# A change to a kernel

A Trainium2 kernel in Tile. Each change is traced through the code before it is run; then its result is given, and at the end why.

## The inputs

From the reference program:

~~~python
D_MODEL = 1024
BATCH = 1
SEQ = 2048
DEPTH = 1
DEC_BATCH = 1
DEC_SEQ = 64
PAST_LEN = 1024
CHUNK = 64
N_META = 16
EPS = 1e-6
F32 = jnp.float32
SSD_HEADS = 8
SSD_HEAD_DIM = 64
SSD_INNER = SSD_HEADS * SSD_HEAD_DIM
SSD_GROUPS = 2
SSD_STATE = 128
SSD_CONV = 4
SSD_CONV_DIM = SSD_INNER + 2 * SSD_GROUPS * SSD_STATE
SSD_IN = SSD_INNER + SSD_CONV_DIM + SSD_HEADS
RW_HEADS = 8
RW_HEAD_DIM = 64
RW_DIM = RW_HEADS * RW_HEAD_DIM
RW_DECAY_LORA = 64
RW_A_LORA = 64
RW_GATE_LORA = 128
RW_IN = 3 * RW_DIM + RW_DECAY_LORA + RW_A_LORA + RW_GATE_LORA
RW_GN_EPS = 64e-5
HG_HEADS = 4
HG_KEY = 128
HG_VAL = 128
HG_KDIM = HG_HEADS * HG_KEY
HG_VDIM = HG_HEADS * HG_VAL
HG_IN = 2 * HG_KDIM + 2 * HG_VDIM
D_MIX = SSD_INNER + RW_DIM + HG_VDIM
N_IN = SSD_IN + RW_IN + HG_IN
D_FF = -(-8 * D_MODEL // (3 * 256)) * 256
EXP_CLAMP = 60.0
kernel_name = 'hymba_ssd_rwkv7_hgrn2_stream_step'
~~~

The reference program's inputs, by name, type and shape:

~~~text
x_prompt: float32 [1, 2048, 1024]
x_sample: float32 [1, 64, 1024]
state_ssm: float32 [1, 1, 8, 64, 128]
state_conv: float32 [1, 1, 3, 1024]
state_rwkv: float32 [1, 1, 8, 64, 64]
state_shift: float32 [1, 1, 1792]
state_hgrn: float32 [1, 1, 4, 128, 128]
meta_tokens: float32 [16, 1024]
norm1_w: float32 [1, 1024]
w_in: float32 [1, 1024, 5384]
conv_w: float32 [1, 4, 1024]
conv_b: float32 [1, 1024]
dt_bias: float32 [1, 8]
a_log: float32 [1, 8]
d_skip: float32 [1, 8]
ssd_norm_w: float32 [1, 512]
rw_mu: float32 [1, 1792]
rw_w0: float32 [1, 512]
rw_w2: float32 [1, 64, 512]
rw_a0: float32 [1, 512]
rw_a2: float32 [1, 64, 512]
rw_g2: float32 [1, 128, 512]
rw_kk: float32 [1, 512]
rw_ka: float32 [1, 512]
rw_rk: float32 [1, 512]
rw_lnx_w: float32 [1, 512]
rw_lnx_b: float32 [1, 512]
hg_lb_logits: float32 [1, 512]
hg_norm_w: float32 [1, 512]
w_out: float32 [1, 1536, 1024]
norm2_w: float32 [1, 1024]
w_gate: float32 [1, 1024, 2816]
w_up: float32 [1, 1024, 2816]
w_down: float32 [1, 2816, 1024]
final_norm_w: float32 [1024]
~~~

## The kernel

This version passes the check below. Parts that the changes do not touch are left out, as marked.

~~~python
import math
from contextlib import ExitStack
import numpy as np
import concourse.bass as bass
import concourse.tile as tile
from concourse import mybir
F32 = mybir.dt.float32
F32R = mybir.dt.float32r
BF16 = mybir.dt.bfloat16
U8 = mybir.dt.uint8
AF = mybir.ActivationFunctionType
ALU = mybir.AluOpType
PSUM = bass.MemoryType.PSUM
DRAM = bass.MemoryType.DRAM
MUL, ADD, SUB, MAX, MIN = ALU.mult, ALU.add, ALU.subtract, ALU.max, ALU.min
P = 128
D = 1024
KD = D // P
DFF = 2816
NFF = DFF // P
NT = 17
LEN = [80] + [128] * 16
CHUNKS = [[0, 1, 2], [3, 4, 5], [6, 7, 8], [9, 10, 11], [12, 13, 14], [15, 16]]
BLOCKS = [[0, 1], [2, 3], [4, 5]]
EARLY = [[0, 1, 2], [3, 4, 5], [6, 7, 8]]
LATE = [[9, 10, 11, 12], [13, 14, 15, 16]]
SUPER = EARLY + LATE
GB, SB_ = 2, 3
RB, WB = 4, 5
HEAD = 4
SWITCH = 14
HALF = 12
EPS = 1e-6
CDEC = math.exp(-0.5)
CF = 2
GKS = 1
GLO = 3
URB = 6
RWX, HSX, HSD = 1.05, 1.0, 6.0
COL = 1 / 2360
AHEAD = 4
KOUT = [8, 9, 10, 11, 0, 1, 2, 3, 4, 5, 6, 7]
DB, UB = 1, 5
DSTEP = (-1, 2, 6, 9)
FW = 4
CW = 384
Z0, XBC0, DT0, RW0, HG0 = 0, 512, 1536, 1544, 3336
_CV = {}
# ... lines 49 to 56 left out
NCV = _n
NCB = 24
def _bc(ap, dim, n):
    u = ap.unsqueeze(dim)
    shape = list(u.shape)
    shape[dim] = n
    return u.broadcast_to(shape)
def body(tc, A, O, blocks=None, supers=None, dbg=None):
    nc = tc.nc
    V, S, G, T = nc.vector, nc.scalar, nc.gpsimd, nc.tensor
# ... lines 67 to 70 left out
    def pool(st, name, bufs=1, **kw):
        return st.enter_context(tc.tile_pool(name=name, bufs=bufs, **kw))
    cst = pool(es, "cst")
    dram = pool(es, "scr", space=DRAM)
    uid = [0]
    def mk(p, shape, dt=F32, tag=None, bufs=None):
        uid[0] += 1
        kw = {} if bufs is None else {"bufs": bufs}
        return p.tile(list(shape), dt, tag=tag, name=f"{tag}_{uid[0]}", **kw)
    def const(name, shape, dt=F32):
        return cst.tile(list(shape), dt, tag=name, name=name)
    def cload(name, shape, src=None):
        t = const(name, shape)
        nc.sync.dma_start(t, A[name] if src is None else src)
        return t
    def mm(out, lhsT, rhs, start, stop):
        T.matmul(out, lhsT, rhs, start=start, stop=stop)
    flat = lambda ap: ap.rearrange("p a b -> p (a b)")
    by = lambda ap, n: ap.rearrange("p (a b) -> p a b", b=n)
    h64 = lambda ap: by(ap, 64)
    ring = pool(es, "ring")
    gps = pool(es, "gps", space=PSUM)
    stA = ExitStack()
    mx = pool(stA, "mx", side="right")
    mps = pool(stA, "mps", space=PSUM)
    dtp = pool(stA, "dtp", side="right")
    dst = mk(dtp, [P, CW], tag="dst", bufs=1)
    stG = ExitStack()
    gp = pool(stG, "gp")
    def x_rows(t):
        if t == 0:
            return [(A["x_sample"], 0, 64), (A["meta"], 64, 16)]
        return [(A["x_prompt"][(t - 1) * P:t * P, :], 0, P)]
    def fetch(tiles):
        xs = []
        for t in tiles:
            xt = mk(gp, [P, D], tag="x", bufs=3)
            for src, r0, n in x_rows(t):
                nc.sync.dma_start(xt[r0:r0 + n], src)
            xs.append(xt)
        return xs
    def norm_rows(p, name, tag="nw"):
        w = mk(p, [P, D], tag=tag, bufs=1)
        nc.sync.dma_start(w, A[name].partition_broadcast(P))
        return w
    x0 = fetch(CHUNKS[sbs[0][0]][:1])
    nw1 = norm_rows(gp, "norm1")
    ident = cload("ident", [P, P])
    cv = cload("cvec", [P, NCV])
    cb = cload("cbc", [P, NCB], A["cbc"].partition_broadcast(P))
    c = lambda n: cv[:, _CV[n][0]:_CV[n][1]]
    b4 = lambda ap: _bc(ap, 2, P)
    half = const("half", [P, 8])
    G.memset(half, -0.5)
    epsk = const("epsk", [P, 1])
    G.memset(epsk, 1e-12)
    rmask = const("rmask", [P, 8, 64], BF16)
    G.memset(rmask, 1.0)
    G.memset(rmask[:, :, 0:1], 0.0)
    Pt = const("Pt", [P, 8, 65])
    G.memset(Pt[:, :, 0:1], 1.0)
    TT = const("TT", [P, 8, P])
    G.memset(TT, 0.0)
    carry, scarry = const("carry", [P, 14]), const("scarry", [P, 14])
    ccarry, sccarry = const("ccarry", [P, 8, 3]), const("sccarry", [P, 8, 3])
    lb, oml, tmp4, mx4 = (const(n, [P, 4]) for n in ("lb", "oml", "tmp4", "mx4"))
    V.tensor_copy(mx4, c("lbl"))
    V.tensor_tensor(tmp4, c("lbl"), mx4, SUB)
    S.activation(tmp4, tmp4, AF.Exp)
    V.reciprocal(mx4, tmp4)
    V.tensor_tensor(tmp4, tmp4, mx4, MUL)
    V.tensor_tensor(lb, tmp4, tmp4, SUB)
    V.tensor_scalar(oml, lb, -1.0, 1.0, MUL, ADD)
    nea = const("nea", [P, 8])
    S.activation(nea, cb[:, 8:16], AF.Exp)
    V.tensor_scalar(nea, nea, -1.0, None, MUL)
    omu = const("omu", [P, 14])
    V.tensor_scalar(omu, c("mu"), -1.0, 1.0, MUL, ADD)
    cwh = const("cwh", [P, 40])
    V.tensor_scalar(cwh, cv[:, _CV["convw"][0]:_CV["convb"][1]], 0.5, None, MUL)
    kah = const("kah", [P, 4])
    V.tensor_scalar(kah, c("ka"), 0.5, None, MUL)
    wab = const("wab", [P, 8])
    V.tensor_scalar(wab, c("wa0"), 0.5, None, MUL)
    hgwh = const("hgwh", [P, 4])
    V.tensor_scalar(hgwh, c("hgw"), 0.5, None, MUL)
    NG = {"rw": 14, "hg": 20, "ss": 12}
    scr = {(g, ci): dram.tile([P, len(CHUNKS[ci]), n, P], F32, tag=f"{g}{ci}", name=f"{g}{ci}")
           for g, n in NG.items() for ci in range(len(CHUNKS))}
    cscr = [dram.tile([len(ts), 8, P], F32, tag=f"cu{ci}", name=f"cu{ci}") for ci, ts in enumerate(CHUNKS)]
    yscr = [[dram.tile([P, 4, P], F32, tag=f"y{k}_{t}", name=f"y{k}_{t}") for t in range(NT)] for k in range(3)]
    where = {t: (ci, j) for ci, ts in enumerate(CHUNKS) for j, t in enumerate(ts)}
    gbank = lambda: mk(gps, [P, 512], tag="g", bufs=4)
    units = [0]
    split = {}
    def load_unit(src):
        key = str(src)
        wt = mk(ring, [P, 2, 512], F32, tag="w", bufs=WB)
        hi, lo = wt[:, 0].bitcast(F32R), wt[:, 1].bitcast(F32R)
        if key in split:
            nc.sync.dma_start(wt, split[key])
            return hi, lo
        raw = mk(ring, [P, 512], tag="raw", bufs=RB)
        nc.sync.dma_start(raw, src)
        S.activation(hi, raw, AF.Copy)
        units[0] += 1
        (G if units[0] % 4 < GLO else V).tensor_tensor(lo, raw, wt[:, 0], SUB)
        d = split[key] = dram.tile([P, 2, 512], F32, tag=f"w{units[0]}", name=f"w{units[0]}")
        nc.sync.dma_start(d, wt)
        return hi, lo
    def inv_rms(p, ss, n, w, mult, eps):
        V.tensor_scalar(ss[:n], ss[:n], mult, eps, MUL, ADD)
        rs = mk(p, [P, w], tag=f"rs{w}", bufs=2)
        G.tensor_tensor(rs[:n], ss[:n], half[:n, 0:w], ALU.pow)
        return rs
    def rms_scaled(p, xt, n, wbc, hs, dump=None):
        ss = mk(p, [P, 1], tag="ss", bufs=2)
# ... lines 188 to 195 left out
        for k4 in range(2):
            cs = slice(k4 * 512, k4 * 512 + 512)
            V.scalar_tensor_tensor(hs[k4][:n], xt[:n, cs], rs[:n], wbc[:n, cs], MUL, MUL)
    def transposed(h, k4, n, hi, lo, col, bank):
        pt = by(bank(), P)
        for k in range(4):
            T.transpose(pt[:, k, :n], h[:n, k * P:(k + 1) * P], ident[:n, :n])
        ho, lw = (x[:, 4 * k4:4 * k4 + 4, col:col + n] for x in (hi, lo))
        S.activation(ho, pt[:, :, :n], AF.Copy)
        V.tensor_tensor(lw, pt[:, :, :n], ho.bitcast(F32), SUB)
    def gemm_cm(w, hTs):
        banks = [gbank() for _ in hTs]
        for k0 in range(0, KD, 4):
            hi, lo = load_unit(w[:, k0 * P:(k0 + 4) * P])
            for ps, ((hhi, hlo), n) in zip(banks, hTs):
                for k in range(k0, k0 + 4):
                    wh, wl = (x[:, (k - k0) * P:(k - k0 + 1) * P] for x in (hi, lo))
                    mm(ps[:, :n], wh, hhi[:, k, :n], k == 0, False)
                    mm(ps[:, :n], wh, hlo[:, k, :n], False, False)
                    mm(ps[:, :n], wl, hhi[:, k, :n], False, k == KD - 1)
                yield 12 * n * COL
        return banks
    def gemm_tm(w, hT, tiles):
        banks = [gbank() for _ in tiles]
        for k in range(KD):
            wh, wl = load_unit(w[k * P:(k + 1) * P, :])
            for ps, (o, n) in zip(banks, tiles):
                a, l = (x[:, k, o:o + n] for x in hT)
                mm(ps[:n], a, wh, k == 0, False)
                mm(ps[:n], a, wl, False, False)
                mm(ps[:n], l, wh, False, k == KD - 1)
            yield 3 * len(tiles) * 512 * COL
        return banks
# ... lines 229 to 242 left out
    class Chunk:
        def __init__(self, ci):
            self.ci, self.tiles = ci, CHUNKS[ci]
            self.lens = [LEN[t] for t in self.tiles]
            self.N = sum(self.lens)
            self.nt = len(self.tiles)
            self.offs = [sum(self.lens[:i]) for i in range(self.nt)]
            self.first = self.tiles[0] == 0
        def fetch(self):
            self.x = fetch(self.tiles)
        def load(self):
            hi, lo = self.hT = [mk(gp, [P, KD, CW], F32R, tag=tag, bufs=2) for tag in ("hhi", "hlo")]
            hs = [(xt[:, :512], xt[:, 512:]) for xt in self.x]
            for j, n in enumerate(self.lens):
                o = self.offs[j]
                rms_scaled(gp, self.x[j], n, nw1, hs[j], hi[:n, :, o:o + P])
                yield 0.0
                for k4 in range(2):
                    transposed(hs[j][k4], k4, n, hi, lo, o, gbank)
                    yield 0.5
        def store(self, g, ct, st):
            d = scr[g, self.ci]
            if self.first:
                nc.sync.dma_start(d[:, 0, ct, 0:80], st[:, 0:80])
                nc.sync.dma_start(d[:, 1:, ct, :], by(st[:, 80:self.N], P))
            else:
                nc.sync.dma_start(d[:, :, ct, :], by(st[:, :self.N], P))
        def stage(self):
            return mk(gp, [P, CW], tag="stage", bufs=SB_)
        def rw(self, ct, ps):
            N = self.N
# ... lines 274 to 293 left out
        def hg(self, ct, ps):
            N = self.N
# ... lines 296 to 311 left out
        def rows(self, g, s0, w, fn):
            banks = yield from gemm_tm(w, self.hT, list(zip(self.offs, self.lens)))
            for j, (n, ps) in enumerate(zip(self.lens, banks)):
                for hf in range(2):
                    st = self.stage()[:, :256]
                    if n < P:
                        G.memset(st[64:], 0.0)
                    fn(st[:n], ps[:n, 256 * hf:256 * hf + 256])
                    nc.sync.dma_start(scr[g, self.ci][:, j, s0 + 2 * hf:s0 + 2 * hf + 2, :], by(st, P))
        def v(self):
            return self.rows("hg", 8, A["w_v"], lambda st, ps: S.activation(st, ps, AF.Copy))
        def z(self):
            def gate(st, ps):
                S.activation(st, ps, AF.Tanh, scale=0.5)
                V.scalar_tensor_tensor(st, st, 1.0, ps, ADD, MUL)
            return self.rows("ss", 8, A["w_z"], gate)
        def xb(self, ct, ps):
            N = self.N
            raw = mk(gp, [P, CW + 8], tag="graw", bufs=GB)
            if self.first:
                M = N + 3
# ... lines 333 to 337 left out
            else:
                M = N
# ... lines 340 to 357 left out
        def dt(self, ps):
# ... lines 359 to 384 left out
            V.tensor_tensor(u2, u, u, MUL)
            V.tensor_scalar(pl, u2, 1.0 / 15.0, None, MUL)
            for k in (13, 11, 9, 7, 5, 3):
                V.scalar_tensor_tensor(pl, pl, 1.0 / k, u2, ADD, MUL)
            V.scalar_tensor_tensor(pl, pl, 1.0, u, ADD, MUL)
            V.tensor_scalar(dx, dx, 0.0, None, MAX)
            res = mk(dtp, [P, 2, 3, 8], tag="dt", bufs=4)
            V.scalar_tensor_tensor(res[:, 0, :nt], pl, 2.0, dx, MUL, ADD)
            if self.first:
                V.tensor_scalar(res[:, 0, 0], res[:, 0, 0], c("vmask"), None, MUL)
            la = res[:, 1]
            V.tensor_tensor(la[:, :nt], res[:, 0, :nt], _bc(nea, 1, nt), MUL)
            j0 = 1 if self.first else 0
            yield
            p1 = gbank()[:, 0:72].rearrange("p (a j h) -> p a j h", a=3, h=8)
            mm(flat(p1[:, 0, j0:nt]), triu, flat(la[:, j0:nt]), True, True)
            mm(flat(p1[:, 1, j0:nt]), ones, flat(la[:, j0:nt]), True, True)
            if self.first:
                mm(p1[:, 0, 0], triu0, la[:, 0], True, True)
                mm(p1[:, 1, 0], blk1, la[:, 0], True, True)
                mm(p1[:, 2, 0], ones[0:64, :], la[0:64, 0], True, True)
            cu = mk(dtp, [P, 3, 8], tag="cu", bufs=4)
            ex = mk(dtp, [P, 3, 3, 8], tag="ex", bufs=4)
# ... lines 408 to 426 left out
    def g1(cis, fn, w, cts, after=None):
        for ct in cts:
            banks = yield from gemm_cm(w[ct], [(chunk[ci].hT, chunk[ci].N) for ci in cis])
            for ci, ps in zip(cis, banks):
                getattr(chunk[ci], fn)(ct, ps)
            if after:
                after(ct)
    CB_ = 2
    cbank = lambda: mk(mps, [P, 512], tag="c", bufs=CB_)
    hbank = lambda: mk(mps, [P, 512], tag="h", bufs=1)
    ur = lambda: mk(mx, [P, 512], tag="ur", bufs=URB)
    us = lambda: mk(mx, [P, 512], tag="us", bufs=UB)
    b4k = lambda: mk(mx, [P, 1024], tag="b4k", bufs=3)
    def head_sums(x, y, s):
        V.tensor_tensor(s, x, y, MUL)
        hi, lo = ur().bitcast(F32R), ur().bitcast(F32R)
        S.activation(hi, s, AF.Copy)
        V.tensor_tensor(lo, s, hi.bitcast(F32), SUB)
        yield 2.0
        ps = cbank()
        mm(ps, blk1r, hi, True, False)
        mm(ps, blk1r, lo, False, True)
        return ps
    def rw_mixer(t):
        ci, j = where[t]
        n = LEN[t]
        rin = mk(mx, [P, 14, P], tag="rin", bufs=1)
        if t == 0:
            G.memset(rin[:, :, 80:], 0.0)
        nc.sync.dma_start(rin[:, :, :n], scr["rw", ci][:, j, :, :n])
        yield 8.0
        rv, kv, vt = rin[:, 0:4], rin[:, 4:8], rin[:, 8:12]
        S.activation(rin[0:64, 12], rin[0:64, 12], AF.Tanh)
        sg = mk(mx, [P, P], tag="sg", bufs=1)
        S.activation(sg, rin[:, 13], AF.Tanh, scale=0.5)
        V.tensor_scalar(sg, sg, 0.5, 0.5, MUL, ADD)
        yield 1.0
        pw, pa = cbank(), cbank()
        for p in range(4):
            for r, o in ((slice(0, 64), pw), (slice(64, 128), pa)):
                mm(o[:, p * P:(p + 1) * P], wa2[r, p * P:(p + 1) * P], rin[r, 12], True, True)
        cum = ur()
        for p in range(4):
            S.activation(by(cum, P)[:, p], by(pw, P)[:, p], AF.Tanh, scale=0.5, bias=wab[:, p:p + 1])
        V.tensor_scalar(cum, cum, 0.5, 0.5, MUL, ADD)
        if t == 0:
            G.memset(by(cum, P)[:, :, 80:], 0.0)
        a = by(ur(), P)
        for p in range(4):
            S.activation(a[:, p], by(pa, P)[:, p], AF.Tanh, scale=0.5, bias=wab[:, 4 + p:5 + p])
        yield 2.5
        V.tensor_tensor_scan(cum, flat(rmask), cum, 0.0, MUL, ADD)
        S.activation(Pt[:, :, 1:65], h64(cum), AF.Exp, scale=-CDEC)
        S.activation(cum, cum, AF.Exp, scale=CDEC)
        yield 1.0
        pi = h64(cum)
        kk = by(ur(), P)
        V.tensor_tensor(kk, kv, b4(c("kk")), MUL)
        kp = by(ur(), P)
        pss = yield from head_sums(flat(kk), flat(kk), flat(kp))
        S.activation(flat(kp), pss, AF.Ln, bias=epsk)
        S.activation(flat(kp), flat(kp), AF.Exp, scale=-0.5)
        yield 1.5
        V.tensor_tensor(kk, kk, kp, MUL)
        V.scalar_tensor_tensor(kp, a, -1.0, b4(kah), ADD, MUL)
        V.scalar_tensor_tensor(kp, kp, 1.0, kv, ADD, MUL)
        bv = mk(mx, [P, 4, P], tag="bv", bufs=1)
        V.tensor_tensor(bv, rv, b4(c("rk")), MUL)
        psb = yield from head_sums(flat(bv), flat(kp), flat(bv))
        V.tensor_tensor(bv, by(psb, P), vt, MUL)
        V.tensor_tensor(bv, bv, b4(c("lnb")), ADD)
        yield 1.5
        ptv = Pt.rearrange("p (a c) q -> p a c q", c=2)
        v5 = lambda ap: ap.rearrange("p a (c q) -> p a c q", q=64)
        V.tensor_tensor(v5(rv), v5(rv), ptv[:, :, :, 1:65], MUL)
        V.scalar_tensor_tensor(v5(kv), v5(kk), -1.0, ptv[:, :, :, 0:64], MUL, MUL)
        V.scalar_tensor_tensor(kk, a, 1.0, kk, ADD, MUL)
        BK = b4k().rearrange("p (a b c) -> p a b c", b=2, c=64)
        V.scalar_tensor_tensor(BK[:, :, 0, :], h64(flat(kk)), 0.5, pi, MUL, MUL)
        V.tensor_tensor(BK[:, :, 1, :], h64(flat(kp)), pi, MUL)
        yield 4.0
        L = mk(mx, [P, 2, 8, P], tag="L", bufs=1)
        for p2 in range(2):
            pb = cbank(), cbank()
            for i in range(4):
                p, cc = 2 * p2 + i // 2, i % 2
                for e in range(2):
                    r = slice(64 * e, 64 * e + 64)
                    mm(pb[e][:, i * P:(i + 1) * P], flat(BK[r, 2 * p + cc, :, :]),
                       rin[r, p:8:4, 64 * cc:64 * cc + 64], True, True)
            for e in range(2):
                V.tensor_tensor(L[:, e, 4 * p2:4 * p2 + 4, :], by(pb[e], P), _bc(rwmask, 1, 4), MUL)
            yield 2.0
        psc = dram.tile([2, 2, 8, 32, 32], F32, tag="psc", name=f"psc{t}", bufs=2)
        for d in range(2):
            for e in range(2):
                nc.sync.dma_start(psc[d, e].rearrange("q i t -> i q t"),
                            L[32 * d:32 * d + 32, e, :, RWA + 32 * d:RWA + 32 * d + 32])
        bk3 = BK.rearrange("p a b c -> p a (b c)")
        V.tensor_tensor(bk3, bk3, Pt[:, :, 64:65].broadcast_to([P, 8, P]), MUL)
        pc = mk(mx, [P, 8], tag="pc", bufs=1)
        V.tensor_copy(pc, Pt[:, :, 64])
        yield 2.0
        Up = b4k().rearrange("p (a b) -> p a b", b=32)
        Xp = mk(mx, [P, 8, 32], tag="Xp", bufs=1)
        tp = mk(mx, [P, 128], tag="tp", bufs=1)
        for g in range(4):
            nc.sync.dma_start(flat(Up[32 * g:32 * g + 32]), psc.rearrange("d e q i t -> (d e q) (i t)"))
        G.tensor_copy(Xp, xinit)
        tbk = by(b4k(), P)
        for q in range(2):
            pb = cbank()
            for i in range(4):
                T.transpose(pb[:, i * P:(i + 1) * P], flat(BK[:, 4 * q + i]), ident)
            S.activation(tbk[:, 4 * q:4 * q + 4, :], by(pb, P), AF.Copy)
            yield 1.0
        Z = b4k().rearrange("p (c h q) -> p c h q", c=2, q=64)
        G.memset(Z[0:64], 0.0)
        pv = cbank()
        for p in range(4):
            T.transpose(pv[:, p * P:(p + 1) * P], vt[:, p], ident)
        for cc in range(2):
            S.activation(flat(Z[64:128, cc]), pv[64 * cc:64 * cc + 64, :], AF.Copy)
        for q in range(31):
            m, w = q // 4 + 1, 31 - q
            tv = by(tp[:, 0:m * w], w)
            V.tensor_tensor(tv, _bc(Xp[:, 0:m, q], 2, w), _bc(Up[:, q, q + 1:32], 1, m), MUL)
            V.tensor_tensor(Xp[:, 0:m, q + 1:32], Xp[:, 0:m, q + 1:32], tv, ADD)
            if q % 4 == 3:
                yield 3.5
        yield 1.0
        psx = dram.tile([32, 32, 32], F32, tag="psx", name=f"psx{t}", bufs=2)
        for g in range(4):
            nc.sync.dma_start(psx.rearrange("q (m g) t -> g q m t", g=4)[g], Xp[32 * g:32 * g + 32])
        for d in range(2):
            for e in range(2):
                q0, r = 16 * d + 8 * e, slice(64 * e + 32 * d, 64 * e + 32 * d + 32)
                nc.sync.dma_start(TT[r, :, r], psx[q0:q0 + 8].rearrange("q i t -> i q t"))
        XA, XT = ur(), ur()
        nc.sync.dma_start(by(XA[0:32], 32), psx[0:16].rearrange("q i t -> i q t"))
        yield 6.0
        V.transpose(XT[0:32], XA[0:32])
        yield 1.0
        py = cbank()
        up = [slice(64 * e, 64 * e + 32) for e in range(2)]
        dn = [slice(64 * e + 32, 64 * e + 64) for e in range(2)]
        for e in range(2):
            for q in range(8):
                mm(py[dn[e], q * 32:(q + 1) * 32], L[0:32, e, q, RWA + 32:RWA + 64], by(XT[0:32], 32)[:, 8 * e + q], True, True)
        V.tensor_copy(XA[dn[0], 0:256], py[dn[0], 0:256])
        S.activation(XA[dn[1], 0:256], py[dn[1], 0:256], AF.Copy)
        yield 1.0
        px = cbank()
        for q in range(8):
            for e in range(2):
                mm(px[up[e], q * 32:(q + 1) * 32], XA[dn[e], q * 32:(q + 1) * 32], TT[dn[e], q, dn[e]], True, True)
        V.tensor_copy(TT[up[0], :, dn[0]], by(px[up[0], 0:256], 32))
        S.activation(TT[up[1], :, dn[1]], by(px[up[1], 0:256], 32), AF.Copy)
        yield 1.0
        half_ = [slice(64 * e, 64 * e + 64) for e in range(2)]
        po = mk(mps, [P, 512], tag="po", bufs=1)
        for cc in range(2):
            if t == 0 and cc == 1:
                G.memset(Srw, 0.0)
            ts_ = slice(64 * cc, 64 * cc + 64)
            oc = slice(64 * cc, 64 * cc + 64)
            zc = flat(Z[:, cc])
            pr = cbank()
            hd = [(p, e, pr[half_[e], p * 64:(p + 1) * 64]) for p in range(4) for e in range(2)]
            for p, e, o in hd:
                mm(o, kv[half_[e], p, ts_], Srw[half_[e], p, half_[e]], p == 0, False)
            for p, e, o in hd:
                mm(o, L[:, e, 2 * p + cc, RWA:RWA + 64], Z[:, cc, 2 * p + e, :], False, p == 3)
            for p in range(4):
                mm(po[oc, p * P:(p + 1) * P], rv[:, p, ts_], Srw[:, p, :], p == 0, False)
            G.tensor_tensor(Srw, Srw, _bc(pc[:, cc:8:2], 2, P), MUL)
            RH = ur()
            V.tensor_copy(RH[:, 0:128], pr[:, 0:128])
            S.activation(RH[:, 128:256], pr[:, 128:256], AF.Copy)
            yield 1.0
            pz = cbank()
            for p in range(4):
                mm(pz[:, p * 64:(p + 1) * 64], TT[:, 2 * p + cc, :], RH[:, p * 64:(p + 1) * 64], True, True)
            V.tensor_copy(Z[0:64, cc, 0:8:2, :], h64(pz[0:64, 0:256]))
            S.activation(Z[0:64, cc, 1:8:2, :], h64(pz[64:128, 0:256]), AF.Copy)
            yield 1.0
            pd = cbank()
            for p in range(4):
                mm(pd[:, p * P:(p + 1) * P], tbk[:, 2 * p + cc, :], zc[:, p * P:(p + 1) * P], True, True)
            for e in range(2):
                r = slice(64 * e, 64 * e + 64)
                V.tensor_tensor(Srw[r, :, r], by(pd, P)[r, :, r], Srw[r, :, r], ADD)
            for p in range(4):
                for e in range(2):
                    h = 2 * p + e
                    mm(po[oc, h * 64:(h + 1) * 64], L[:, e, 2 * p + cc, 64 - RWA:128 - RWA], Z[:, cc, h, :], False, h == 7)
            if t == 0 and cc == 0:
                for e in range(2):
                    r = slice(64 * e, 64 * e + 64)
                    G.dma_start(O["s_rwkv"][r], Srw[r, :, r])
            yield 1.0
        if t == last_tile:
            for e in range(2):
                r = slice(64 * e, 64 * e + 64)
                G.dma_start(O["p_rwkv"][r], Srw[r, :, r])
        streams.append(Stream(rw_tail(t, po, sg, bv), RWX))
    def rw_tail(t, po, sg, bv):
        of = ur()
        os_ = h64(of)
        S.activation(of, po, AF.Copy)
        stt = mk(mx, [P, 8, 6], tag="bst", bufs=1)
        ag = mk(mx, [P, 8, 2], tag="bag", bufs=1)
        for h in range(8):
            V.bn_stats(stt[:, h, :], os_[:, h, :])
        for h in range(8):
            V.bn_aggr(ag[:, h, :], stt[:, h, :])
        rs, rs2 = mk(mx, [P, 8], tag="rs8", bufs=1), mk(mx, [P, 8], tag="rs8b", bufs=1)
        V.tensor_scalar(rs, ag[:, :, 1], 64e-5, None, ADD)
        G.tensor_tensor(rs2, rs, half, ALU.pow)
        V.tensor_tensor(os_, os_, ag[:, :, 0:1].broadcast_to([P, 8, 64]), SUB)
        V.tensor_tensor(os_, os_, _bc(rs2, 2, 64), MUL)
        yield 6.0
        ptr = by(cbank(), P)
        for p in range(4):
            T.transpose(ptr[:, p, :], of[:, p * P:(p + 1) * P], ident)
        pg = by(cbank(), P)
        for p in range(4):
            mm(pg[:, p, :], g2[:, p * P:(p + 1) * P], sg, True, True)
        ys = by(ur(), P)
        V.tensor_tensor(ys, ptr, b4(c("lnw")), MUL)
        V.tensor_tensor(ys, ys, bv, ADD)
        V.tensor_tensor(ys, pg, ys, MUL)
        G.dma_start(yscr[1][t], ys)
        done.add((1, t))
        yield 0.0
    def hg_mixer(t):
        ci, j = where[t]
        n = LEN[t]
        hin = mk(mx, [P, 20, P], tag="hin", bufs=1)
        src = scr["hg", ci][:, j]
        if t == 0:
# ... lines 668 to 674 left out
        Q, F, vi, gate, K = (hin[:, 4 * i:4 * i + 4] for i in range(5))
        yield
        At = mk(mx, [P, 4, P], tag="At", bufs=1)
        def key_sums(x, y, s, hi, lo):
            shape = list(x.shape)
# ... lines 680 to 688 left out
            yield
            pb = hbank()[:, :n]
            mm(pb, onesr, hi, True, False)
            mm(pb, onesr, lo, False, True)
            return pb
        p0 = yield from key_sums(K, Q, flat(At), us(), us())
        V.tensor_tensor(At, by(p0, P), _bc(ident, 1, 4), MUL)
        V.tensor_tensor(Q, Q, F, MUL)
        yield
        tot = F
        b = 1
        while b <= 64:
            if b < 64 or t != 0:
                if b == 1:
# ... lines 703 to 705 left out
                    mk1 = hgm[:, 0, :].rearrange("p (m two) -> p m two", two=2)[:, :, 1]
                    V.copy_predicated(kq[2][:, :, :, 1], _bc(mk1, 1, 4), by(p1, 64))
                elif b == 2:
                    kq = [x.rearrange("p h (m four) -> p (h m) four", four=4) for x in (K, Q)]
                    p2 = yield from key_sums(_bc(kq[0][:, :, 0:2], 3, 2), _bc(kq[1][:, :, 2:4], 2, 2), us(), us(), us())
                    p2 = p2.rearrange("p (h m a b) -> p h m a b", h=4, a=2, b=2)
                    a4 = At.rearrange("p h (m four) -> p h m four", four=4)
                    for jj in range(2):
                        mk2 = hgm[:, 1 + jj, :].rearrange("p (m four) -> p m four", four=4)
                        for h in range(4):
                            V.copy_predicated(a4[:, h, :, 2:4], mk2[:, :, 2:4], p2[:, h, :, jj, :])
                elif b <= 8:
                    pl = by(hbank(), P)
                    for h in range(4):
                        mm(pl[:, h, :], K[:, h, :], Q[:, h, :], True, True)
                    if b < 8:
                        V.copy_predicated(At, _bc(hgm[:, 3, :], 1, 4), pl)
                else:
                    for h in range(4):
                        for r0 in range(0, P, 2 * b):
                            mm(pl[r0:r0 + b, h, r0 + b:r0 + 2 * b], K[:, h, r0:r0 + b], Q[:, h, r0 + b:r0 + 2 * b], True, True)
                nb = 64 // b
                qv = Q.rearrange("p h (n two b) -> p (h n) two b", two=2, b=b)
                kv = K.rearrange("p h (n two b) -> p (h n) two b", two=2, b=b)
                tv = tot.rearrange("p h (n two) -> p (h n) two", two=2)
                V.tensor_tensor(qv[:, :, 1, :], qv[:, :, 1, :], tv[:, :, 0:1].broadcast_to([P, 4 * nb, b]), MUL)
                V.tensor_tensor(kv[:, :, 0, :], kv[:, :, 0, :], tv[:, :, 1:2].broadcast_to([P, 4 * nb, b]), MUL)
                nt_ = mk(mx, [P, 4, nb], tag=f"tot{nb}", bufs=1)
                V.tensor_tensor(flat(nt_), tv[:, :, 0], tv[:, :, 1], MUL)
                tot = nt_
                if b < 8:
                    yield
            b *= 2
        V.copy_predicated(At, _bc(hgm[:, 4 if t else 5, :], 1, 4), pl)
        yield
        pk = hbank()
        for h in range(4):
            T.transpose(pk[:, h * P:(h + 1) * P], K[:, h, :], ident)
        Kt = F
        S.activation(flat(Kt), pk, AF.Copy)
        if t == 0:
            G.memset(Q[:, :, 64:], 0.0)
        yield
        po = hbank()
        for h in range(4):
            o = po[:, h * P:(h + 1) * P]
            mm(o, At[:, h, :], vi[:, h], True, False)
            mm(o, Q[:, h, :], Shg[:, h, :], False, True)
        ss = mk(mx, [P, 4], tag="hss", bufs=1)
        yt = Q
        S.activation(flat(yt), po, AF.Copy)
        for h in range(4):
            S.activation(At[:, h], yt[:, h], AF.Square, accum_out=ss[:, h:h + 1])
        rs = inv_rms(mx, ss, P, 4, 1.0 / P, EPS)
        yield
        segs = [(0, P, tot[:, :, 0:1])] if t else [(0, 64, tot[:, :, 0:1]), (64, P, None)]
        for si, (r0, r1, tt) in enumerate(segs):
            pd = by(hbank(), P)
            for h in range(4):
                mm(pd[:, h, :], Kt[r0:r1, h, :], vi[r0:r1, h], True, True)
            if tt is not None:
                V.tensor_tensor(Shg, Shg, tt.broadcast_to([P, 4, P]), MUL)
                V.tensor_tensor(Shg, pd, Shg, ADD)
            else:
                V.tensor_copy(Shg, pd)
            if t == 0 and si == 0:
                G.dma_start(O["s_hgrn"].rearrange("h k v -> k h v"), Shg)
        if t == last_tile:
            G.dma_start(O["p_hgrn"].rearrange("h k v -> k h v"), Shg)
        for h in range(4):
            S.activation(yt[:, h], yt[:, h], AF.Copy, scale=rs[:, h:h + 1])
# ... lines 777 to 784 left out
    def ss_mixer(t):
        ci, j = where[t]
        n = LEN[t]
        sin = mk(mx, [P, 12, P], tag="sin", bufs=1)
        src = scr["ss", ci][:, j]
        if t == 0:
# ... lines 791 to 798 left out
        ex = [ch.ex[:, i, j] for i in range(3)]
        sm = lambda tag, w=8: mk(mx, [P, w], tag=tag, bufs=1)
        tri = triu if t else triu0
        dec = mk(mx, [P, 8, P], tag="dec", bufs=DB)
        nc.sync.dma_start(flat(dec), cscr[ci][j:j + 1].rearrange("o h i -> o (h i)").partition_broadcast(P))
        for h in range(8):
            S.activation(dec[:, h, :], dec[:, h, :], AF.Relu, scale=-1.0, bias=cu[:, h:h + 1])
        S.activation(dec, dec, AF.Exp, scale=-1.0)
        M2 = [dec[:, 0:4], dec[:, 4:8]]
        yield
        pcb = hbank()
        for g in range(2):
            mm(pcb[:, g * P:(g + 1) * P], Bm[:, g], Cm[:, g], True, True)
        for g in range(2):
            T.transpose(pcb[:, 256 + g * P:256 + (g + 1) * P], Bm[:, g], ident)
        cB_ = us()
        cbm = by(cB_[:, 0:256], P)
        V.tensor_tensor(cbm, by(pcb[:, 0:256], P), _bc(tri, 1, 2), MUL)
        Bt = cB_[:, 256:512]
        S.activation(Bt, pcb[:, 256:512], AF.Copy)
        for g in range(2):
            V.tensor_tensor(M2[g], M2[g], _bc(cbm[:, g, :], 1, 4), MUL)
        yield
        px = hbank()
        for q in range(4):
            T.transpose(px[:, q * P:(q + 1) * P], x[:, q], ident)
        xdt = flat(x)
        V.tensor_tensor(h64(xdt), h64(px), _bc(dt, 2, 64), MUL)
        yb = us()
        V.tensor_tensor(h64(yb), h64(px), _bc(cb[:, 16:24], 2, 64), MUL)
        xw = us()
        V.tensor_tensor(h64(xw), h64(xdt), _bc(ex[1], 2, 64), MUL)
        yield
        pY = hbank()
        for h in range(8):
            mm(pY[:, h * 64:(h + 1) * 64], M2[h // 4][:, h % 4, :], xdt[:, h * 64:(h + 1) * 64], True, True)
        V.tensor_tensor(yb, pY, yb, ADD)
        yield
        pI = hbank()
        for g in range(2):
            mm(pI[:, g * 256:(g + 1) * 256], Cm[:, g], Sss[:, g * 256:(g + 1) * 256], True, True)
        yi = flat(M2[0])
        V.tensor_tensor(h64(yi), h64(pI), _bc(ex[0], 2, 64), MUL)
        V.tensor_tensor(yb, yb, yi, ADD)
        yield
        segs = [(0, P, True)] if t else [(0, 64, True), (64, P, False)]
        for si, (r0, r1, carry_) in enumerate(segs):
            pS = hbank()
            for g in range(2):
                mm(pS[:, g * 256:(g + 1) * 256], Bt[r0:r1, g * P:(g + 1) * P], xw[r0:r1, g * 256:(g + 1) * 256], True, True)
            if carry_:
                V.tensor_tensor(h64(Sss), h64(Sss), _bc(ex[2], 2, 64), MUL)
                V.tensor_tensor(Sss, pS, Sss, ADD)
            else:
                V.tensor_copy(Sss, pS)
            if t == 0 and si == 0:
                G.dma_start(O["s_ssm"], Sss)
        if t == last_tile:
            G.dma_start(O["p_ssm"], Sss)
        yield
        V.tensor_tensor(yb, flat(z), yb, MUL)
        ss = sm("sss", 2)
        for g in range(2):
            S.activation(yi[:, g * 256:(g + 1) * 256], yb[:, g * 256:(g + 1) * 256], AF.Square, accum_out=ss[:, g:g + 1])
        rs = inv_rms(mx, ss, P, 2, 1.0 / 256, 4 * EPS)
        for g in range(2):
            S.activation(yb[:, g * 256:(g + 1) * 256], yb[:, g * 256:(g + 1) * 256], AF.Copy, scale=rs[:, g:g + 1])
        yield
        pt = by(hbank(), P)
        for q in range(4):
            T.transpose(pt[:, q, :], yb[:, q * P:(q + 1) * P], ident)
        ys = M2[1]
        V.tensor_tensor(ys, pt, b4(c("ssdw")), MUL)
        G.dma_start(yscr[0][t], ys)
        done.add((0, t))
    def hs_mixer(t):
        live = [hg_mixer(t), ss_mixer(t)]
        while live:
            live = [g for g in live if next(g, g) is not g]
            yield HSD
# ... lines 879 to 881 left out
    class Stream:
        def __init__(self, gen, scale):
            self.gen, self.scale, self.t, self.live = gen, scale, now[0], True
        def step(self):
            d = next(self.gen, None)
            if d is None:
                self.live = False
            else:
                self.t = max(self.t, now[0] - 1.0) + d * self.scale
    def mixers(kind, fn):
        for t in range(last_tile + 1):
            while t not in ready[kind]:
                yield 0.5
            yield from fn(t)
    def weave(*gens):
        gens = list(gens)
        while gens:
            for g in list(gens):
                d = next(g, None)
                if d is None:
                    gens.remove(g)
                else:
                    yield d
    def flow(gen):
        for cost in gen:
            now[0] += cost
            for s in list(streams):
                while s.live and s.t <= now[0]:
                    s.step()
            streams[:] = [s for s in streams if s.live]
    def drain(keys):
        while not all(k in done for k in keys):
            for s in list(streams):
                s.step()
            streams[:] = [s for s in streams if s.live]
    ALLY = lambda tiles: [(k, t) for k in range(3) for t in tiles]
    RWA = 64
    flow(first.load())
    triu = cload("triu", [P, P])
    triu0 = cload("triu0", [P, P])
    wa2 = cload("wa2", [P, 512])
    g2 = cload("g2", [P, 512])
    hgm = const("hgm", [P, 6, P], U8)
    raw8 = by(mk(mx, [P, 1024], tag="b4k", bufs=3), P)
    nc.sync.dma_start(raw8[:, 0:6], A["hgmask"])
    nc.sync.dma_start(raw8[:, 6], A["blk1"])
    G.memset(raw8[:, 7], 1.0)
    V.tensor_copy(hgm, raw8[:, 0:6])
    xinit = const("xinit", [P, 8, 32], U8)
    raw_ = mk(mx, [P, 1024], tag="b4k", bufs=3)
    rawx = by(raw_[:, 0:256], 32)
    nc.sync.dma_start(rawx, A["xinit"])
    V.tensor_copy(xinit, rawx)
    rwmask = const("rwmask", [P, P], BF16)
    nc.sync.dma_start(raw_[:, 256:384], A["rwmask"])
    V.tensor_copy(rwmask, raw_[:, 256:384])
    blk1r, onesr = const("blk1r", [P, P], F32R), const("onesr", [P, P], F32R)
    V.tensor_copy(blk1r, raw8[:, 6])
    V.tensor_copy(onesr, raw8[:, 7])
    blk1, ones = blk1r.bitcast(F32), onesr.bitcast(F32)
    Srw, Shg, Sss = const("Srw", [P, 4, P]), const("Shg", [P, 4, P]), const("Sss", [P, 512])
    G.memset(Srw, 0.0)
    for e in range(2):
        nc.sync.dma_start(Srw[64 * e:64 * e + 64, :, 64 * e:64 * e + 64], A["rw_s0"][64 * e:64 * e + 64])
    nc.sync.dma_start(Shg, A["hg_s0"])
    nc.sync.dma_start(Sss, A["ss_s0"])
    def projection():
        for si, sb in enumerate(sbs):
            tiles = sum([CHUNKS[ci] for ci in sb], [])
            head = (lambda ci: chunk[ci].v()) if si else (lambda ci: g1([ci], "rw", A["w_rw"], range(HEAD)))
            yield from head(sb[0])
            for ci in sb[1:]:
                if si == 0:
# ... lines 955 to 959 left out
            banks = yield from gemm_dt(A["w_dt"], [(chunk[ci].hT, chunk[ci].N) for ci in sb])
            dts = [chunk[ci].dt(ps) for ci, ps in zip(sb, banks)]
            def after(ct):
                if ct in DSTEP:
                    for d in dts:
                        next(d, None)
# ... lines 966 to 996 left out
    class Ffn:
        def __init__(self, pools, tiles, width, silu, dbank, tbank):
            self.fp, self.wp, self.hp = pools
            self.tiles, self.W, self.silu, self.dbank, self.tbank = tiles, width * P, silu, dbank, tbank
            self.due = None
            self.nt = len(tiles)
            self.lens = [P if t else 64 for t in tiles]
            self.N = sum(self.lens)
            self.offs = [sum(self.lens[:i]) for i in range(self.nt)]
        def w2k(self):
            return mk(self.fp, [P, 512], tag="w2k", bufs=4)
        def hl(self, p, tag, n, bufs=1):
            return [mk(p, [P, n, self.W], F32R, tag=tag + x, bufs=bufs) for x in ("hi", "lo")]
        def rows(self, m, hl, k0, yr=None):
            for i, t in enumerate(self.tiles):
                yr = yr or mk(self.fp, [P, 4, P], tag="yr", bufs=2)
                nc.sync.dma_start(yr, yscr[m][t])
                hi, lo = (x[:, k0:k0 + 4, i * P:i * P + P] for x in hl)
                S.activation(hi, yr, AF.Copy)
                V.tensor_tensor(lo, yr, hi.bitcast(F32), SUB)
                yr = None
        def start(self):
            yr = mk(self.fp, [P, 4, P], tag="yr", bufs=2)
            self.y3 = self.hl(self.fp, "y3", 4)
            self.rows(2, self.y3, 0, yr)
# ... lines 1022 to 1031 left out
            def scaled(i):
                hs[i] = self.w2k(), self.w2k()
                rms_scaled(fp, acc[:, i, :], self.lens[i], nw, hs[i])
            def add(i):
                n = self.lens[i]
                V.tensor_tensor(acc[:n, i, cs], banks[i][:n], acc[:n, i, cs], ADD)
            def mms(i, k, wh, wl):
                yh, yl = (ya[0][:, k], ya[1][:, k]) if k < 8 else (y3[0][:, k - 8], y3[1][:, k - 8])
                ti = slice(i * P, i * P + P)
                mm(banks[i], yh[:, ti], wh, k == KOUT[0], False)
                mm(banks[i], yh[:, ti], wl, False, False)
                mm(banks[i], yl[:, ti], wh, False, k == KOUT[-1])
# ... lines 1044 to 1069 left out
        def ffn(self, fa, fb):
            NS = slice(0, self.N)
# ... lines 1072 to 1092 left out
        def rest(self):
            f0, mhi, mlo = self.due
            fw = norm_rows(*((self.hp, "fw", "fw") if self.silu else (self.fp, "fw", "nw")))
            wds = [self.down_units(f0, hf) for hf in range(2)]
            for i in range(self.nt):
                for hf in range(2):
                    self.down_tile(i, hf, mhi, mlo, wds[hf])
                    yield 3 * CF * 512 * COL
                self.final(i, fw)
        def down(self, f0, mhi, mlo):
            for hf in range(2):
                wds = self.down_units(f0, hf)
                for i in range(self.nt):
                    self.down_tile(i, hf, mhi, mlo, wds)
                    yield 3 * CF * 512 * COL
        def down_units(self, f0, hf):
            return [load_unit(A["w_down"][f * P:(f + 1) * P, hf * 512:hf * 512 + 512]) for f in range(f0, f0 + CF)]
        def down_tile(self, i, hf, mhi, mlo, wds):
            o, n, cs = self.offs[i], self.lens[i], slice(hf * 512, hf * 512 + 512)
            ps = self.dbank()
            for f, (hi, lo) in enumerate(wds):
                a, l = mhi[:, f, o:o + P], mlo[:, f, o:o + P]
                mm(ps, a, hi, f == 0, False)
                mm(ps, a, lo, False, False)
                mm(ps, l, hi, False, f == CF - 1)
            V.tensor_tensor(self.acc[:n, i, cs], ps[:n], self.acc[:n, i, cs], ADD)
# ... lines 1119 to 1181 left out
def _chan(a):
    a = a.reshape(-1, a.shape[-1] // P, P)
    return a.transpose(2, 0, 1).reshape(P, -1)
def _cm_units(w, cols):
    w = w[:, cols[0]:cols[1]]
    n = w.shape[1] // P
    return np.ascontiguousarray(w.reshape(KD, P, n, P).transpose(2, 1, 0, 3).reshape(n, P, KD * P))
def _tm_units(w, ku, kt=KD):
    n = w.shape[1]
    return np.ascontiguousarray(w.reshape(kt // ku, ku, P, n).transpose(0, 2, 1, 3).reshape(kt // ku, P, ku * n))
def prep(inp):
    g = {k: np.asarray(v) for k, v in inp.items()}
    f4 = np.float32
    A = {}
# ... lines 1196 to 1243 left out
OUTS = {
# ... lines 1245 to 1248 left out
def post(r):
    def states(p):
        ssm = r[p + "_ssm"].reshape(P, 8, 64).transpose(1, 2, 0)
        conv = r[p + "_conv"].transpose(2, 1, 0).reshape(3, 1024)
        rw = r[p + "_rwkv"].reshape(2, 64, 4, 64).transpose(2, 0, 3, 1).reshape(8, 64, 64)
        sh = r[p + "_shift"].transpose(1, 0).reshape(1792)
        return tuple(np.ascontiguousarray(a)[None, None] for a in (ssm, conv, rw, sh, r[p + "_hgrn"]))
    return (r["y_prompt"][None], r["y_sample"][None]) + states("p") + states("s")
def kernel(**inputs):
    import concourse.bacc as _bacc
    from concourse.bass_utils import run_bass_kernel_spmd as _run
    arrays = prep(inputs)
    nc = _bacc.Bacc("TRN2", target_bir_lowering=False, num_devices=1)
    A = {n: nc.dram_tensor("in_" + n, a.shape, mybir.dt.from_np(a.dtype), kind="ExternalInput").ap()
         for n, a in arrays.items()}
    O = {n: nc.dram_tensor("out_" + n, s, F32, kind="ExternalOutput").ap() for n, s in OUTS.items()}
    with tile.TileContext(nc, schedule_with_timeline_sim=True) as tc:
        body(tc, A, O)
    r = _run(nc, [{"in_" + n: a for n, a in arrays.items()}], core_ids=[0])
    return post({n: r.results[0]["out_" + n] for n in OUTS})
~~~

## The check

Each version is built for the chip and then run in the instruction-level simulator with its race detector on. The run must end, and the outputs must be finite and agree with the reference within bounds. A version can fail by a data race, a semaphore race, a deadlock, NaN or inf, wrong values, a read of memory that it has not written, or a refusal by the build. The simulator fills memory that was never written with NaN and refuses most reads of bytes that still belong to an earlier tile. Tile gives a tile its slot at its first write; tiles of one tag take their slots in the order in which the code first writes them, while other ready work may be reordered; a deadlock over slots is found when the kernel is built.

## Change 1, to the kernel above

~~~diff
--- before.py
+++ after.py
@@ -26,7 +26,7 @@
 LATE = [[9, 10, 11, 12], [13, 14, 15, 16]]
 SUPER = EARLY + LATE
 GB, SB_ = 2, 3
-RB, WB = 4, 5
+RB, WB = 3, 5
 HEAD = 4
 SWITCH = 14
 HALF = 12
@@ -84,7 +84,11 @@
         nc.sync.dma_start(t, A[name] if src is None else src)
         return t
     def mm(out, lhsT, rhs, start, stop):
-        T.matmul(out, lhsT, rhs, start=start, stop=stop)
+        return T.matmul(out, lhsT, rhs, start=start, stop=stop)
+    def in_turn(ins):
+        for a, b in zip(ins, ins[1:]):
+            tc.add_manual_dep(b.ins, a.ins.name, mybir.DependencyInfo(
+                mybir.DependencyClass.NoSync, mybir.DependencyReason.DATA), reason="in turn")
     flat = lambda ap: ap.rearrange("p a b -> p (a b)")
     by = lambda ap, n: ap.rearrange("p (a b) -> p a b", b=n)
     h64 = lambda ap: by(ap, 64)
@@ -129,7 +133,7 @@
     G.memset(rmask[:, :, 0:1], 0.0)
     Pt = const("Pt", [P, 8, 65])
     G.memset(Pt[:, :, 0:1], 1.0)
-    TT = const("TT", [P, 8, P])
+    TT = const("TT", [P, 8, 64])
     G.memset(TT, 0.0)
     carry, scarry = const("carry", [P, 14]), const("scarry", [P, 14])
     ccarry, sccarry = const("ccarry", [P, 8, 3]), const("sccarry", [P, 8, 3])
@@ -462,9 +466,8 @@
         V.tensor_scalar(sg, sg, 0.5, 0.5, MUL, ADD)
         yield 1.0
         pw, pa = cbank(), cbank()
-        for p in range(4):
-            for r, o in ((slice(0, 64), pw), (slice(64, 128), pa)):
-                mm(o[:, p * P:(p + 1) * P], wa2[r, p * P:(p + 1) * P], rin[r, 12], True, True)
+        in_turn([mm(o[:, p * P:(p + 1) * P], wa2[r, p * P:(p + 1) * P], rin[r, 12], True, True)
+                 for p in range(4) for r, o in ((slice(0, 64), pw), (slice(64, 128), pa))])
         cum = ur()
         for p in range(4):
             S.activation(by(cum, P)[:, p], by(pw, P)[:, p], AF.Tanh, scale=0.5, bias=wab[:, p:p + 1])
@@ -508,12 +511,14 @@
         L = mk(mx, [P, 2, 8, P], tag="L", bufs=1)
         for p2 in range(2):
             pb = cbank(), cbank()
+            ins = []
             for i in range(4):
                 p, cc = 2 * p2 + i // 2, i % 2
                 for e in range(2):
                     r = slice(64 * e, 64 * e + 64)
-                    mm(pb[e][:, i * P:(i + 1) * P], flat(BK[r, 2 * p + cc, :, :]),
-                       rin[r, p:8:4, 64 * cc:64 * cc + 64], True, True)
+                    ins.append(mm(pb[e][:, i * P:(i + 1) * P], flat(BK[r, 2 * p + cc, :, :]),
+                                  rin[r, p:8:4, 64 * cc:64 * cc + 64], True, True))
+            in_turn(ins)
             for e in range(2):
                 V.tensor_tensor(L[:, e, 4 * p2:4 * p2 + 4, :], by(pb[e], P), _bc(rwmask, 1, 4), MUL)
             yield 2.0
@@ -561,7 +566,7 @@
         for d in range(2):
             for e in range(2):
                 q0, r = 16 * d + 8 * e, slice(64 * e + 32 * d, 64 * e + 32 * d + 32)
-                nc.sync.dma_start(TT[r, :, r], psx[q0:q0 + 8].rearrange("q i t -> i q t"))
+                nc.sync.dma_start(TT[r, :, 32 * d:32 * d + 32], psx[q0:q0 + 8].rearrange("q i t -> i q t"))
         XA, XT = ur(), ur()
         nc.sync.dma_start(by(XA[0:32], 32), psx[0:16].rearrange("q i t -> i q t"))
         yield 6.0
@@ -570,8 +575,8 @@
         py = cbank()
         up = [slice(64 * e, 64 * e + 32) for e in range(2)]
         dn = [slice(64 * e + 32, 64 * e + 64) for e in range(2)]
-        for e in range(2):
-            for q in range(8):
+        for q in range(8):
+            for e in range(2):
                 mm(py[dn[e], q * 32:(q + 1) * 32], L[0:32, e, q, RWA + 32:RWA + 64], by(XT[0:32], 32)[:, 8 * e + q], True, True)
         V.tensor_copy(XA[dn[0], 0:256], py[dn[0], 0:256])
         S.activation(XA[dn[1], 0:256], py[dn[1], 0:256], AF.Copy)
@@ -579,56 +584,64 @@
         px = cbank()
         for q in range(8):
             for e in range(2):
-                mm(px[up[e], q * 32:(q + 1) * 32], XA[dn[e], q * 32:(q + 1) * 32], TT[dn[e], q, dn[e]], True, True)
-        V.tensor_copy(TT[up[0], :, dn[0]], by(px[up[0], 0:256], 32))
-        S.activation(TT[up[1], :, dn[1]], by(px[up[1], 0:256], 32), AF.Copy)
+                mm(px[up[e], q * 32:(q + 1) * 32], XA[dn[e], q * 32:(q + 1) * 32], TT[dn[e], q, 32:64], True, True)
+        V.tensor_copy(TT[up[0], :, 32:64], by(px[up[0], 0:256], 32))
+        S.activation(TT[up[1], :, 32:64], by(px[up[1], 0:256], 32), AF.Copy)
         yield 1.0
         half_ = [slice(64 * e, 64 * e + 64) for e in range(2)]
-        po = mk(mps, [P, 512], tag="po", bufs=1)
+        hd = [(p, e) for p in range(4) for e in range(2)]
+        zc = lambda cc, p, e: Z[:, cc, 2 * p + e, :]
+        before = []
         for cc in range(2):
             if t == 0 and cc == 1:
-                G.memset(Srw, 0.0)
-            ts_ = slice(64 * cc, 64 * cc + 64)
-            oc = slice(64 * cc, 64 * cc + 64)
-            zc = flat(Z[:, cc])
+                state[0] = mk(mx, [P, 4, P], tag="Srw", bufs=3)
+                G.memset(state[0], 0.0)
+            Srw = state[0]
+            before.append(Srw)
             pr = cbank()
-            hd = [(p, e, pr[half_[e], p * 64:(p + 1) * 64]) for p in range(4) for e in range(2)]
-            for p, e, o in hd:
-                mm(o, kv[half_[e], p, ts_], Srw[half_[e], p, half_[e]], p == 0, False)
-            for p, e, o in hd:
-                mm(o, L[:, e, 2 * p + cc, RWA:RWA + 64], Z[:, cc, 2 * p + e, :], False, p == 3)
-            for p in range(4):
-                mm(po[oc, p * P:(p + 1) * P], rv[:, p, ts_], Srw[:, p, :], p == 0, False)
-            G.tensor_tensor(Srw, Srw, _bc(pc[:, cc:8:2], 2, P), MUL)
+            o = lambda p, e: pr[half_[e], p * 64:(p + 1) * 64]
+            for p, e in hd:
+                mm(o(p, e), kv[half_[e], p, half_[cc]], Srw[half_[e], p, half_[e]], p == 0, False)
+            for p, e in hd:
+                mm(o(p, e), L[:, e, 2 * p + cc, RWA:RWA + 64], zc(cc, p, e), False, p == 3)
+            new = state[0] = mk(mx, [P, 4, P], tag="Srw", bufs=3)
+            G.tensor_tensor(new, Srw, _bc(pc[:, cc:8:2], 2, P), MUL)
             RH = ur()
             V.tensor_copy(RH[:, 0:128], pr[:, 0:128])
             S.activation(RH[:, 128:256], pr[:, 128:256], AF.Copy)
             yield 1.0
             pz = cbank()
-            for p in range(4):
-                mm(pz[:, p * 64:(p + 1) * 64], TT[:, 2 * p + cc, :], RH[:, p * 64:(p + 1) * 64], True, True)
+            o = lambda p, e: pz[half_[e], p * 64:(p + 1) * 64]
+            for p, e in hd:
+                mm(o(p, e), TT[half_[e], 2 * p + cc, :], RH[half_[e], p * 64:(p + 1) * 64], True, True)
             V.tensor_copy(Z[0:64, cc, 0:8:2, :], h64(pz[0:64, 0:256]))
             S.activation(Z[0:64, cc, 1:8:2, :], h64(pz[64:128, 0:256]), AF.Copy)
             yield 1.0
             pd = cbank()
-            for p in range(4):
-                mm(pd[:, p * P:(p + 1) * P], tbk[:, 2 * p + cc, :], zc[:, p * P:(p + 1) * P], True, True)
+            o = lambda p, e: pd[half_[e], p * 64:(p + 1) * 64]
+            for p, e in hd:
+                mm(o(p, e), tbk[:, 2 * p + cc, half_[e]], zc(cc, p, e), True, True)
             for e in range(2):
-                r = slice(64 * e, 64 * e + 64)
-                V.tensor_tensor(Srw[r, :, r], by(pd, P)[r, :, r], Srw[r, :, r], ADD)
-            for p in range(4):
-                for e in range(2):
-                    h = 2 * p + e
-                    mm(po[oc, h * 64:(h + 1) * 64], L[:, e, 2 * p + cc, 64 - RWA:128 - RWA], Z[:, cc, h, :], False, h == 7)
+                r = half_[e]
+                V.tensor_tensor(new[r, :, r], h64(pd[r, 0:256]), new[r, :, r], ADD)
             if t == 0 and cc == 0:
                 for e in range(2):
-                    r = slice(64 * e, 64 * e + 64)
-                    G.dma_start(O["s_rwkv"][r], Srw[r, :, r])
+                    r = half_[e]
+                    G.dma_start(O["s_rwkv"][r], new[r, :, r])
             yield 1.0
+        po = mk(mps, [P, 512], tag="po", bufs=1)
+        for p in range(4):
+            for cc in range(2):
+                mm(po[half_[cc], p * P:(p + 1) * P], rv[:, p, half_[cc]], before[cc][:, p, :], p == 0, False)
+        for p, e in hd:
+            for cc in range(2):
+                h = 2 * p + e
+                mm(po[half_[cc], h * 64:(h + 1) * 64], L[:, e, 2 * p + cc, 64 - RWA:128 - RWA], zc(cc, p, e), False, h == 7)
+        yield 1.0
         if t == last_tile:
             for e in range(2):
-                r = slice(64 * e, 64 * e + 64)
-                G.dma_start(O["p_rwkv"][r], Srw[r, :, r])
+                r = half_[e]
+                G.dma_start(O["p_rwkv"][r], state[0][r, :, r])
         streams.append(Stream(rw_tail(t, po, sg, bv), RWX))
     def rw_tail(t, po, sg, bv):
         of = ur()
@@ -717,7 +730,9 @@
                 elif b <= 8:
                     pl = by(hbank(), P)
                     for h in range(4):
-                        mm(pl[:, h, :], K[:, h, :], Q[:, h, :], True, True)
+                        for r0 in range(0, P, 32):
+                            r = slice(r0, r0 + 32)
+                            mm(pl[r, h, r], K[:, h, r], Q[:, h, r], True, True)
                     if b < 8:
                         V.copy_predicated(At, _bc(hgm[:, 3, :], 1, 4), pl)
                 else:
@@ -831,7 +846,8 @@
         yield
         pY = hbank()
         for h in range(8):
-            mm(pY[:, h * 64:(h + 1) * 64], M2[h // 4][:, h % 4, :], xdt[:, h * 64:(h + 1) * 64], True, True)
+            for r in (slice(0, 64), slice(64, 128)):
+                mm(pY[r, h * 64:(h + 1) * 64], M2[h // 4][:, h % 4, r], xdt[:, h * 64:(h + 1) * 64], True, True)
         V.tensor_tensor(yb, pY, yb, ADD)
         yield
         pI = hbank()
@@ -939,7 +955,9 @@
     V.tensor_copy(blk1r, raw8[:, 6])
     V.tensor_copy(onesr, raw8[:, 7])
     blk1, ones = blk1r.bitcast(F32), onesr.bitcast(F32)
-    Srw, Shg, Sss = const("Srw", [P, 4, P]), const("Shg", [P, 4, P]), const("Sss", [P, 512])
+    Shg, Sss = const("Shg", [P, 4, P]), const("Sss", [P, 512])
+    Srw = mk(mx, [P, 4, P], tag="Srw", bufs=3)
+    state = [Srw]
     G.memset(Srw, 0.0)
     for e in range(2):
         nc.sync.dma_start(Srw[64 * e:64 * e + 64, :, 64 * e:64 * e + 64], A["rw_s0"][64 * e:64 * e + 64])
~~~

### Trace

1. The diff, hunk by hunk.
- `RB` 4 to 3: tag "raw" in `ring` loses one 2 KiB slot.
- `mm` returns the instruction; `in_turn` adds NoSync edges between consecutive matmuls.
- `TT` shrinks from [P, 8, 128] to [P, 8, 64], 2 KiB less per partition.
- `pw`/`pa` matmuls and the `pb` matmuls: same operands, chained by `in_turn`.
- `TT` DMA writes go to columns `32*d:32*d+32`.
- `py` loop order swapped; `px` reads and writes `TT` columns `32:64`.
- The `cc` loop: `Srw` becomes a rotating tag (bufs=3, pool `mx`); `pz` and `pd` split by half; `po` matmuls move after the loop; state outputs read `new` and `state[0]`.
- `hg_mixer`, b = 4 and 8: `pl` gets only diagonal 32×32 blocks.
- `pY` split into two 64-partition outputs.
- The initial `Srw` comes from the new tag; `state = [Srw]`.

2. "raw" at 3 slots. In `load_unit`, each `raw` is written by its DMA and read by the Copy into `hi` and the SUB into `lo`. A `raw` is freed once its `wt` slot exists, and `WB` stays 5. `down_units` holds at most 4 `wt` tiles (two halves × CF=2), under 5. No new cycle arises.

3. `in_turn`. Is the direction right? `add_manual_dep(b.ins, a.ins.name, ...)` records the edge on b towards a, which matches the name "in turn". All instructions are on TensorE. `pw` (rows 0:64) and `pa` (rows 64:128) are separate tiles, and `pb[0]`, `pb[1]` are too, so each row tile has its own bank. Every output is start and stop at once, so their order changes no value.

4. `TT` layout. Partitions 64e+32d..+32 get columns 32d..32d+32. For e=1, d=1: partitions 96:128, columns 32:64, which `TT[dn[1], q, 32:64]` reads. The upper-right block is written as `TT[up[e], :, 32:64]`. The lower-left block (`dn[e]`, columns 0:32) is never written after `G.memset(TT, 0.0)` and stays zero. Each head's 64×64 triangle now lies in columns 0:64 of its own partitions. The indices agree.

5. `pz`. For (p, e): lhsT `TT[half_[e], 2p+cc, :]` is [64, 64], rhs `RH[half_[e], p*64:+64]`, out `pz[half_[e], p*64:+64]`. This is the old block-diagonal product without its zero blocks. Do e=0 and e=1, different row tiles, collide in one bank? e=0 writes quadrants 0-1, e=1 quadrants 2-3. The Trainium skill, "PSUM — Partial Sum Buffer", places the measured row-tile collision at one bank × quadrant, and these pairs share no quadrant. The `pr` matmuls with `kv[half_[e], ...]` have this same shape in the passing code, which fits that reading. Columns 0:256 are all written before the two copies read them.

6. `pd`. lhsT `tbk[:, 2p+cc, half_[e]]` is [128, 64] and rhs `Z[:, cc, 2p+e, :]` is [128, 64]. The old diagonal block `by(pd, P)[r, p, r]` used tbk columns r and zc columns p*128+64e, which is head 2p+e. The new read `h64(pd[r, 0:256])` is [64, 4, 64], matches `new[r, :, r]`, and covers only written bytes.

7. "Srw" slots. At t=0: A (initial, memset then DMAs), B = `new` at cc=0, C = zeros at cc=1, D = `new` at cc=1. `before = [A, C]`. D is the fourth tile with 3 slots. A is live until the `po` matmuls after the loop, and C likewise. B's readers are the ADD and the `s_rwkv` DMA, both traced at cc=0, and `before[1]` is C, not B. So B is released without waiting on D, and D can take B's slot.

8. Is a fixed round-robin a danger, with D forced onto A's slot? D's first write `G.tensor_tensor(new, Srw, ...)` would wait on the `po` matmuls. Those read `rv`, A, C, `L` and `Z`. `Z[0:64, 1]` comes from `pz`, `RH` and `pr`, none of which needs D. Only the ADD after `pd` needs D, and `pd` holds one "c" slot while `po` uses its own tag. Tile allocates from the free pool and reorders ready work, so no cycle forms in either case.

9. Middle trip, t=1: `before = [D, E]`, with E new at cc=0 and F new at cc=1. Three tiles are live, equal to bufs=3. A and C were released after tile 0's `po`, which precedes. Last tile: `p_rwkv` reads `state[0]`, the cc=1 `new`, after its ADD. `new` is fully written by the MUL, and the off-diagonal blocks stay zero.

10. `po` accumulation. At p=0, cc=0 `start` clears bits on quadrants 0-1; at cc=1 on quadrants 2-3. The groups are independent by quadrant. p=1..3 overwrite on clear bits at columns p*128. The second loop then adds at h*64. Tile's order among accumulating writes to overlapping ranges is kept by the write-after-write dependency. Could p=1 run before the p=0 start, having disjoint columns? The code traces p=0 first, all four have the same inputs ready, and they are writes into one tile. `before[cc]` holds the undecayed state, as the old read before the MUL did. `Z[:, cc]` is final for both cc. `po` (bufs=1) is read by the previous `rw_tail` at its first line, traced long before.

11. `hg_mixer` diagonal blocks. For r0 = 0, 32, 64, 96: lhsT `K[:, h, r]` is [128, 32], out `pl[r, h, r]`. Column tile 96 with K=128 is a legal position, and `py[dn[1]]` already writes at 96. Values: at b=4 the mask selects pairs within 8-blocks, at b=8 within 16-blocks, both inside the 32-diagonal.

12. The read is wider than the write. At b=4, `V.copy_predicated(At, _bc(hgm[:, 3, :], 1, 4), pl)` names the whole `pl`, [128, 4, 128]. `pl` is a fresh `hbank()` tile, tag "h", bufs=1. Written bytes: partitions 0:32 × columns 0:32 per head, and so on, a quarter of the tile. Partitions 0:32, columns 32:128 are not written under this tile; they hold the earlier "h" tile's bytes (`p2` from `key_sums`, or an `ss_mixer` bank). The old full matmul wrote all 128×128 per head. The mask only chooses what is stored; the source access pattern still covers the stale bytes, and the simulator refuses such a read.

13. The final `copy_predicated` has the same gap. After b=8 diagonals, b=32 fills (0:32, 32:64) and (64:96, 96:128), and b=64 fills (0:64, 64:128) when t≠0. The blocks below the diagonal, such as partitions 32:64 × columns 0:32, are never written.

14. `pY`. lhsT `M2[..][:, h%4, r]` is [128, 64], out `pY[r, h*64:+64]`; both halves and all 8 heads cover the bank before the ADD.

15. Space. `mx` gains 6 KiB; `cst` loses 2 KiB (Srw) and 2 KiB (TT); `ring` loses 2 KiB. The net while `mx` is open is zero.

16. Weighing. Slot, bank and value checks on the RWKV part close. The read in step 12 happens on every schedule, at tile 0, b=4. The open doubt is whether the simulator checks only masked elements of a predicated copy; in that case the version could pass, since selected elements are written. The forecast is a refused read of stale PSUM bytes in `pl`.

Verdict before the run: it reads memory that it has not written, or goes out of bounds (chance of passing: 30 in 100).

### Result

The version read memory that it had not written, or went out of bounds.

~~~text
RuntimeError: Attempt to read data for psum tensor h_762_5631 (id: 194) accessed memory that's potentially conflicting with
  - h_745_5505 (line 79, 
~~~

## Trying a fix

Steps 12 and 13 found this: psum tensor h_762_5631 (id 194) matches `pl`, and h_745_5505 is the slot's earlier owner, created at line 79, `mk`'s return. The message is cut there. Both full-width `copy_predicated` reads need narrowing to written blocks.

~~~diff
--- before.py
+++ after.py
@@ -735,5 +735,7 @@
                             mm(pl[r, h, r], K[:, h, r], Q[:, h, r], True, True)
                     if b < 8:
-                        V.copy_predicated(At, _bc(hgm[:, 3, :], 1, 4), pl)
+                        for r0 in range(0, P, 32):
+                            r = slice(r0, r0 + 32)
+                            V.copy_predicated(At[r, :, r], _bc(hgm[r, 3, r], 1, 4), pl[r, :, r])
                 else:
                     for h in range(4):
@@ -752,5 +754,7 @@
                     yield
             b *= 2
-        V.copy_predicated(At, _bc(hgm[:, 4 if t else 5, :], 1, 4), pl)
+        for r0 in range(0, P, 32):
+            r, w = slice(r0, r0 + 32), slice(r0, P if t or r0 >= 64 else 64)
+            V.copy_predicated(At[r, :, w], _bc(hgm[r, 4 if t else 5, w], 1, 4), pl[r, :, w])
         yield
         pk = hbank()
~~~

Every `pl` read now stays inside written blocks: 32×32 diagonals at b=4, then columns from r0 to 128, or to 64 in tile 0's upper half. The six extra copies take no space. The risk is a mask that selects an element outside those blocks, or a fault in the RWKV part that the refused read hid. Causal masks and unchanged space totals make passing likely. Chance of passing: 83 in 100.

The patched version passed the check.

The run confirms that narrowing both reads to written blocks clears the refused read; no chip run was made. The patch cures the fault for the check, keeps the narrowed matmuls and gives up two single copies for eight. "need narrowing" is too strong, since wider matmul writes would also serve. "Causal masks" guessed at the left-out `prep`; the pass supports it. Neither copy's patch was tested alone.

## Why change 1 failed

The check's rule decides the case: a predicated copy's read of bytes that belong to an earlier tile is refused, whatever the mask would store from them. Before the change, `mm(pl[:, h, :], K[:, h, :], Q[:, h, :], True, True)` wrote the whole fresh tile, and that protected both predicated copies.

A chip is likely unharmed (not run). The Trainium skill, "PSUM — Partial Sum Buffer", states that bytes a matmul leaves unwritten keep their old data and stay readable by VectorE. The mask then discards them.

On a chip. Only the checker objects to this; by the code and the pages no harm to the result on a chip follows (not run).

The trace in hindsight. Step 12 decided it, by the right cause. The patched version agrees with the reference although it never copies from outside the written blocks, which supports that the unprinted masks select nothing there. The refusal then means that the simulator checks the whole source of a predicated copy, which answers step 16's doubt. Step 13's second gap is real by the code; the patched version closes it with the narrowed final copy.

Step 8 is false in "Only the ADD after `pd` needs D": tile 1's `pr` matmuls, its MUL and its `po` matmuls read D too. No cycle follows from that.

Step 11's mask blocks rested on the left-out `prep`, and step 10's issue order was a guess. Step 5 omitted the vendor warning on the PSUM page it cited, that different row tiles may not share a bank at once; `pz` on a chip is not run.

To carry over. When a matmul into a fresh PSUM tile is narrowed to the blocks that a mask selects, compare the written region with the full source pattern of every later reader. A `copy_predicated` over the whole tile counts as a read of all of it.
